# A change to a kernel

A Trainium2 kernel in raw Bass. Each change is traced through the code before it is run; then its result is given, and at the end why.

## The inputs

From the reference program:

~~~python
D_MODEL = 1024
BATCH = 1
SEQ = 256
DEPTH = 1
DEC_BATCH = 1
DEC_SEQ = 64
PAST_LEN = 128
CHUNK = 64
QBLOCK = 128
GLA_HEADS = 4
GLA_DK = D_MODEL // 8
GLA_DV = D_MODEL // 4
GLA_LOW_RANK = 16
GLA_TAU = 16.0
SB_HEADS = 16
SB_DH = D_MODEL // SB_HEADS
N_GROUPS = 4
EXPERTS_PER_GROUP = 8
N_EXPERTS = N_GROUPS * EXPERTS_PER_GROUP
TOP_K_IN_GROUP = 2
EXPERT_FF = D_MODEL // 2
DEEPNORM_ALPHA = (2.0 * DEPTH) ** 0.25
DEEPNORM_BETA = (8.0 * DEPTH) ** -0.25
LN_EPS = 1e-5
GLA_QK = GLA_HEADS * GLA_DK
GLA_V = GLA_HEADS * GLA_DV
SB_W = SB_HEADS * SB_DH
IN_SPLITS = (GLA_QK, GLA_QK, GLA_V, GLA_V, GLA_LOW_RANK, SB_W, SB_W, SB_W, D_MODEL, D_MODEL)
IN_WIDTH = sum(IN_SPLITS)
IN_OFFSETS = tuple(int(o) for o in np.cumsum(IN_SPLITS)[:-1])
kernel_name = "streaming_gla_stickbreak_hmoe"
~~~

The reference program's inputs, by name, type and shape:

~~~text
x_prompt: float32 [1, 256, 1024]
x_sample: float32 [1, 64, 1024]
cache_sb_k: float32 [1, 1, 128, 16, 64]
cache_sb_v: float32 [1, 1, 128, 16, 64]
state_gla: float32 [1, 1, 4, 128, 256]
c_prompt: float32 [1, 1024]
c_sample: float32 [1, 1024]
w_cond: float32 [1, 1024, 6144]
b_cond: float32 [1, 6144]
w_in: float32 [1, 1024, 8208]
w_gla_a2: float32 [1, 16, 512]
b_gla_a: float32 [1, 512]
gla_norm_g: float32 [1, 4, 256]
w_branch_a: float32 [1, 1024, 1024]
w_branch_b: float32 [1, 1024, 1024]
w_out: float32 [1, 1024, 1024]
ln1_g: float32 [1, 1024]
ln1_b: float32 [1, 1024]
w_group: float32 [1, 1024, 4]
b_group: float32 [1, 4]
w_router: float32 [1, 1024, 32]
b_router: float32 [1, 32]
w_exp_gate: float32 [1, 32, 1024, 512]
w_exp_up: float32 [1, 32, 1024, 512]
w_exp_down: float32 [1, 32, 512, 1024]
ln2_g: float32 [1, 1024]
ln2_b: float32 [1, 1024]
~~~

## The kernel

This version passes the check below. Parts that the changes do not touch are left out, as marked.

~~~python
from contextlib import ExitStack
import concourse.bass as bass
from concourse import mybir
F32 = mybir.dt.float32
F32R = mybir.dt.float32r
BF16 = mybir.dt.bfloat16
I32 = mybir.dt.int32
ALU = mybir.AluOpType
ACT = mybir.ActivationFunctionType
AXX = mybir.AxisListType.X
P = 128
D = 1024
KT = D // P
SEQ, DSEQ, PAST = 256, 64, 128
T = SEQ + DSEQ
TR = (128, 128, 64)
TC = (slice(0, 128), slice(128, 256), slice(256, 320))
GH, DK, DV = 4, 128, 256
SH, SD = 16, 64
RANK = 16
# ... lines 21 to 33 left out
CB = 512
CW = KT * CB
DENSE_RING = 2
HI_SLOT, COND_SLOT = 2, 3
RING = 9
# ... lines 39 to 44 stand in the diff
EXTRA = ("cr", "ct", "vat", "vbt")
def projection_groups():
    groups, chunks, turns = [], [], []
    def chunk(matrix, col, slot=None):
        if slot is None:
            slot = sum(c[2] < DENSE_RING for c in chunks) % DENSE_RING
        chunks.append((matrix, col, slot))
    def cond(c, slot=None):
        chunk("cond", c * CB, slot)
        groups.append(("cr", c, "act", len(chunks) - 1))
        turns.append(("ct", c, "act", None))
    def turned():
        groups.extend(turns)
        turns.clear()
# ... lines 59 to 65 stand in the diff
        if name in ("va", "vb"):
            turns.append((name + "t", i, "act", None))
    for n, c in enumerate(COND_ORDER):
        cond(c, n)
        turned()
    groups.append(("lra", 0, "act", None))
    for name, first, n in (("qa", 0, 4), ("ka", 512, 4), ("va", 1024, 8)):
        for i in range(n):
            project(name, i, "in", first)
    turned()
    for name, first in (("qb", 3088), ("kb", 4112), ("vb", 5136)):
        for i in range(KT):
            project(name, i, "in", first)
    turned()
    n = 0
    for name, first in (("ga", 2048), ("gta", 6160), ("gtb", 7184)):
        for i in range(KT):
            project(name, i, "in", first)
# ... lines 84 to 90 left out
    for c in range(2):
        chunk("out", c * CB, OUT_SLOTS[c])
    for n in range(6):
        groups.append(("out", n, "dve", len(chunks) - 2 + n % 2))
    return groups, chunks
GROUPS, DENSE = projection_groups()
ND = len(DENSE)
PROJ_BANKS = 3
PROJECTIONS = [n for n, g in enumerate(GROUPS) if g[0] not in EXTRA + ("lra", "out")]
def group_index(name, i):
    return [g[:2] for g in GROUPS].index((name, i))
def taken_count(upto, engine):
    return sum(g[2] == engine for g in GROUPS[:upto + 1])
def build(nc, a, out):
    ctx = ExitStack()
    with ctx:
        def sb(name, shape, dt=F32, stack=ctx):
            return stack.enter_context(nc.sbuf_tensor(name, shape, dt))
        def sem(name):
            return ctx.enter_context(nc.semaphore(name))
        ident = sb("ident", [P, P])
# ... lines 112 to 116 left out
        ident_b = sb("ident_b", [P, P], BF16)
        mask_sb = sb("mask_sb", [P, 512], BF16)
# ... lines 119 to 138 left out
        s0_ = ExitStack()
        w_lo = [sb(f"w_lo{i}", [P, KT, CB], F32R, s0_) for i in range(DENSE_RING)]
        w_hi = sb("w_hi", [P, KT, CB], F32R, s0_)
        s0_.close()
        ring = [sb(f"ring{i}", [P, CW]) for i in range(DENSE_RING + 1)]
        s1 = ExitStack()
        levels = sb("levels", [P, LEVELS, P], F32, s1)
        qa = sb("qa", [P, GH, T], F32, s1)
        ka = sb("ka", [P, GH, T], F32, s1)
# ... lines 148 to 150 left out
        va = sb("va", [P, 3, D], F32, s1)
# ... lines 152 to 154 left out
        s1_ = ExitStack()
        w_lra_hi = sb("w_lra_hi", [P, KT, RANK], F32R, s1_)
        s1_.close()
        mtmp = sb("mtmp", [P, 2, 512], F32, s1)
        mtmp_s = sb("mtmp_s", [DSEQ, GH, DSEQ], F32, s1)
        s1_ = ExitStack()
        out_lo = [sb(f"out_lo{i}", [P, KT, CB], F32R, s1_) for i in range(2)]
        s1_.close()
        h_hi = sb("h_hi", [P, KT, T], F32R, s1)
        on = sb("on", [P, 3, D], F32, s1)
        s1_ = ExitStack()
        h_lo1 = sb("h_lo1", [P, KT, T], F32R, s1_)
        s1_.close()
# ... lines 168 to 173 stand in the diff
        ab = [sb(f"ab{i}", [P, 512], F32, s1) for i in range(2)]
        s1_ = ExitStack()
        sp_lo = [sb(f"sp_lo{i}", [P, 512], F32R, s1_) for i in range(2)]
        s1_.close()
        sp_ = [sb(f"sp{i}", [P, 512], F32, s1) for i in range(2)]
        wgt = [sb(f"wgt{i}", [P, 512], F32, s1) for i in range(2)]
        s1_ = ExitStack()
        w_lra_lo = sb("w_lra_lo", [P, KT, RANK], F32R, s1_)
        s1_.close()
        w_lra = sb("w_lra", [P, KT, RANK], F32, s1)
        crow = sb("crow", [P, P], F32, s1)
        lraT = ab[1][0:32, 0:T]
        wa2 = sp_[1][0:32, :]
# ... lines 187 to 195 left out
        s1.close()
        s2 = ExitStack()
        s2_ = ExitStack()
        m_hi = sb("m_hi", [P, KT, T], F32R, s2_)
        m_lo = sb("m_lo", [P, KT, T], F32R, s2_)
        s2_.close()
# ... lines 202 to 206 left out
        s2_ = ExitStack()
        cond_slot = sb("cond_slot", [P, CW], F32, s2_)
# ... lines 209 to 211 left out
        s2_.close()
        oa_lo = sb("oa_lo", [P, KT, T], F32R, s2)
        kbtok = sb("kbtok", [P, 3, D], F32, s2)
        s2.close()
        s3 = ExitStack()
        for i in range(2):
            sb(f"unused{i}", [P, KT, T], F32, s3)
# ... lines 219 to 224 stand in the diff
        gf_rows = sb("gf_rows", [P, 2, D])
        ones_b = sb("ones_b", [P, P], BF16)
        tri_b = sb("tri_b", [P, P], BF16)
# ... lines 228 to 247 left out
        s4 = ExitStack()
        ln1 = sb("ln1", [P, 2, D], F32, s4)
        s4.close()
        xrow = [sb(f"xrow{i}", [P, CB]) for i in range(3)]
        xg = hf[:, 1, 0:CB].rearrange("p (q c s) -> p q c s", q=4, c=2)
        gs = hf[:, 0, 0:FF]
        ystage = [sb(f"ystage{i}", [P, CB]) for i in range(3)]
# ... lines 255 to 258 left out
        comb = [ring[3 + t // 2][:, (t % 2) * 2 * D:(t % 2 + 1) * 2 * D] for t in range(3)]
        ln2 = ring[5][:, 0:2 * D].rearrange("p (a d) -> p a d", a=2)
        ybuf = nc.dram_tensor("expert_rows", [4 * T, CB], F32, kind="Internal").ap()
        hbuf = nc.dram_tensor("expert_inputs", [2 * T, CB], F32, kind="Internal").ap()
        bank = [ctx.enter_context(nc.psum_tensor(f"bank{i}", [P, 512], F32)) for i in range(8)]
        names = """const_ready rows_in x_in lra_in misc_in vecs_in x1_in cols_t silu_ready mod_ready xn_ready xn_t xt_ready
            h_dve h_act h_pool hi_ready lo_ready lra_hi lra_lo h_moved ob_hi_ready ob_lo_ready cond_in
            proj_ready taken_act taken_dve xla_ps la_ready b_ps b_ready dec_ready exp_ready pd_ready lev_ps
# ... lines 267 to 270 left out
            flag_ready xr_ps pick_ready plan_ps plan_ready gfr_in gfr_ps gf_ready onehot_ready
            xg_t xg_ready gu_ps gs_ready hrow_ready he_t he_ready down_ps ys_ready scattered0
            scattered1 scattered2 index_ps weighted summed_pool gated_pool comb_in0 comb_in1 comb_in2 vcol_ready
# ... lines 274 to 280 stand in the diff
            def add(self, ins):
                self.n += 1
                return ins.then_inc(self.s, 1)
            def done(self):
                self.eng.wait_ge(self.s, self.n)
        def consumed(i):
            return S["proj_ready"], max(n for n, g in enumerate(GROUPS) if g[3] == i) + 1
        USED = ("gu_ps", "gu_ps", "down_ps")
        def arrived(i):
            slot = DENSE[i][2]
            return (S["cond_in"] if slot == COND_SLOT else chunk_in[slot]), 16 * sum(c[2] == slot for c in DENSE[:i + 1])
        def base(e):
            return 3 * (-e % 3)
        def expert_use(s, turn):
            before = sum(c[2] == s for c in DENSE) if s != COND_SLOT else 0
            return 16 * (before + turn + 1)
        USES = [len(range(b, E, 3)) for b in range(3)]
        SRC = {"cond": a["w_cond"][0], "in": a["w_in"][0], "ba": a["w_branch_a"][0], "bb": a["w_branch_b"][0],
               "out": a["w_out"][0]}
        def out_piece(q):
# ... lines 301 to 307 stand in the diff
            def expert_chunk(e, q, slot):
                s = chunk_in[slot]
                dst = ring[slot]
                if q < 2:
                    w = (a["w_exp_gate"], a["w_exp_up"])[q][0]
                    src = w[bass.ds(e, 1)].rearrange("e (p k) n -> p (e k n)", k=KT)
                    sp.dma_start(dst[:, :], src).then_inc(s, 16)
                else:
                    src = a["w_exp_down"][0][bass.ds(e, 1)].rearrange("e (p f) n -> p (e f n)", f=FT)
                    sp.dma_start(dst[:, :], src).then_inc(s, 16)
            sp.dma_start(rows[0:8, :], a["c_prompt"].rearrange("a (k p) -> (a k) p", p=P)).then_inc(S["rows_in"], 16)
            sp.dma_start(rows[8:16, :], a["c_sample"].rearrange("a (k p) -> (a k) p", p=P)).then_inc(S["rows_in"], 16)
            sp.dma_start(rows[16:64, :], a["b_cond"].rearrange("a (k p) -> (a k) p", p=P)).then_inc(S["rows_in"], 16)
# ... lines 321 to 326 stand in the diff
                    return group_index("ga", 0)
                return consumed(before[-1])[1] if before else 0
            for i in sorted(range(ND), key=freed):
                name, c0, slot = DENSE[i]
                before = [n for n in range(i) if DENSE[n][2] == slot]
                if before:
                    sp.wait_ge(*consumed(before[-1]))
                if slot == COND_SLOT and len(before) == 1:
                    sp.wait_ge(S["go_ps"], 6)
                    sp.wait_ge(S["st_ready"], 4)
                if slot in OUT_SLOTS:
                    sp.wait_ge(S["proj_ready"], group_index("bb", KT - 1) + 1)
                    sp.wait_ge(S["on_t"], KT)
                src = SRC[name].rearrange("(k p) n -> p k n", p=P)[:, :, c0:c0 + CB]
# ... lines 341 to 352 stand in the diff
            expert_chunk(1, 2, 8)
            expert_chunk(2, 0, 3)
            sp.wait_ge(S["hb_t"], 6)
            expert_chunk(2, 1, 4)
            with sp.Fori(0, E // 3 - 1) as it:
                for r in range(3):
                    for q in range(3):
                        sp.wait_ge(S[USED[q]], it * 3 + (r + 1))
                        expert_chunk(it * 3 + (3 + r), q, base(r) + q)
            for e in (30, 31):
                for q in range(3):
                    sp.wait_ge(S[USED[q]], e - 2)
                    expert_chunk(e, q, base(e) + q)
            sp.wait_ge(S["plan_ready"], 1)
            n_over = sp.value_load(plan_i[0:1, 2 * OVER:2 * OVER + 1], min_val=0, max_val=OVER)
            with sp.If(n_over > 0):
                with sp.Fori(0, n_over) as i:
                    e = sp.value_load(plan_i[0:1, bass.ds(i, 1)], min_val=0, max_val=E - 1)
                    for q in range(3):
                        sp.wait_ge(S[USED[q]], i + E)
                        expert_chunk(e, q, q)
# ... lines 374 to 377 left out
        def _(pool):
# ... lines 379 to 383 left out
            ch.add(pool.memset(ident[:, :], 0.0))
            ch.add(pool.memset(eps_col[:, :], EPS))
            ch.add(pool.memset(lraT, 1.0))
            ch.add(pool.memset(mv[:, :, :], 1.0))
            ch.add(pool.memset(silu_c[:, :, :], 0.0))
            select(ident[:, :], [[-1, P]], 0, 1, 1.0, ALU.not_equal)
            ch.done()
            pool.nop().then_inc(S["const_ready"], 1)
# ... lines 392 to 398 stand in the diff
            select(tri_strict[:, :], [[1, P]], -1, -1, 0.0)
            select(tri_tau[:, 0:P], [[1, P]], 0, -1, 0.0)
            for c in (0, 256):
                select(mask_sb[:, c:c + P], [[1, P]], -1, -1, NEG)
            select(mask_sb[:, 448:512], [[1, 64]], -1, -1, NEG)
            select(valid[:, 2:3], [[0, 1]], 63, -1, 0.0)
            select(levels[:, 0, :], [[-1, P]], 0, 1, 0.0, ALU.is_equal)
            for n in range(1, LEVELS):
                size = 2 ** n
                view = levels[:, n, :].rearrange("p (b c) -> p b c", c=size)
# ... lines 409 to 440 left out
            pool.nop().then_inc(S["const_ready"], 1)
            def rest(upto):
                while rests[0] < min(upto, len(PROJECTIONS)):
                    n = rests[0]
# ... lines 445 to 451 stand in the diff
            pool.wait_ge(S["lra_hi"], 1)
            pool.tensor_tensor(w_lra_lo[:, :, :], w_lra[:, :, :], w_lra_hi[:, :, :].bitcast(F32), ALU.subtract)\
                .then_inc(S["lra_lo"], 1)
            for k in range(1, KT, 2):
                pool.wait_ge(S["h_act"], k // 2 + 1)
# ... lines 457 to 462 stand in the diff
                if n < LEVELS - 1:
                    pool.tensor_tensor(acc[0:64, 2, :, 0:64], acc[0:64, 2, :, 0:64],
                                       mtmp_s[:, :, :], ALU.add)
# ... lines 466 to 469 left out
            rest(PROJECTIONS.index(group_index("bb", 0)) + 3)
# ... lines 471 to 475 left out
            rest(PROJECTIONS.index(group_index("ba", 0)) + 3)
            pool.dma_start(w_route[:, :, 0:NG], a["w_group"][0].rearrange("(k p) n -> p k n", p=P)).then_inc(S["x1_in"], 16)
            pool.dma_start(w_route[:, :, NG:NG + E], a["w_router"][0].rearrange("(k p) n -> p k n", p=P)).then_inc(S["x1_in"], 16)
            rest(PROJECTIONS.index(group_index("ba", 0)) + 4)
            pool.dma_start(b_route[:, 0:NG], a["b_group"][0].partition_broadcast(P)).then_inc(S["x1_in"], 16)
            pool.dma_start(b_route[:, NG:NG + E], a["b_router"][0].partition_broadcast(P)).then_inc(S["x1_in"], 16)
            rest(len(PROJECTIONS))
            pool.dma_start(ln1[:, 0, :], a["ln1_g"][0].partition_broadcast(P)).then_inc(S["vecs_in"], 16)
            pool.dma_start(ln1[:, 1, :], a["ln1_b"][0].partition_broadcast(P)).then_inc(S["vecs_in"], 16)
            def gate_diagonals(n):
# ... lines 486 to 488 left out
                pool.tensor_tensor(diag_f.rearrange("p (j i) -> p j i", j=4), ident[:, :].unsqueeze(1).to_broadcast([P, 4, P]),
# ... lines 490 to 544 left out
            for t in range(3):
                n = TR[t]
# ... lines 547 to 554 left out
        def _(act):
# ... lines 556 to 559 left out
            act.wait_ge(S["const_ready"], 1)
            act.dma_start(w_lra[:, :, :], a["w_in"][0].rearrange("(k p) n -> p k n", p=P)[:, :, 3072:3088]).then_inc(S["lra_in"], 16)
            act.dma_start(wa2[0:RANK, :], a["w_gla_a2"][0]).then_inc(S["lra_in"], 16)
            act.dma_start(wa2[RANK:RANK + 1, :], a["b_gla_a"]).then_inc(S["lra_in"], 16)
# ... lines 564 to 566 left out
            def take(name, i):
                n = g[0]
                assert GROUPS[n][:2] == (name, i)
                src = bank[n % PROJ_BANKS]
                act.wait_ge(S["proj_ready"], n + 1)
                if name == "cr":
                    ins = X.activation(crow[:, :], src[:, 0:P], ACT.Copy)
                elif name == "ct":
                    ins = X.activation(mod[:, 4 * i:4 * i + 4, :], src[:, 0:P].rearrange("p (m c) -> p m c", c=32)[:, :, 0:2],
                                       ACT.Copy)
                elif name == "lra":
                    ins = X.activation(lraT[0:RANK, :], src[0:RANK, 0:T], ACT.Copy)
                elif name == "qa":
                    ins = X.activation(qa[:, i, :], src[:, 0:T], ACT.Copy, scale=DK ** -0.5)
                elif name == "qb":
                    ins = X.activation(qb[:, i, :], src[:, 0:T], ACT.Copy, scale=SD ** -0.5)
                elif name == "ka":
                    ins = X.activation(ka[:, i, :], src[:, 0:T], ACT.Copy)
                elif name == "kb":
                    ins = X.activation(kb[:, i, 0:T], src[:, 0:T], ACT.Copy)
                elif name in ("va", "vb"):
                    ins = X.activation(vtmp[i % 2], src[:, 0:T], ACT.Copy)
                elif name in ("vat", "vbt"):
                    dst = va if name == "vat" else vb
                    X.activation(dst[:, 0:2, i * P:i * P + P], src[:, 0:2 * P].rearrange("p (t d) -> p t d", t=2), ACT.Copy)
                    ins = X.activation(dst[0:64, 2, i * P:i * P + P], src[0:64, 2 * P:3 * P], ACT.Copy)
                else:
                    dst = {"ga": ga, "gta": gta, "gtb": gtb}[name]
                    ins = X.activation(dst[:, i, :], src[:, 0:T], ACT.Copy)
                ins.then_inc(S["taken_act"], 1)
                g[0] += 1
                if n in PROJECTIONS:
                    high(PROJECTIONS.index(n) + 3)
            def extras():
                while GROUPS[g[0]][0] in EXTRA:
                    take(*GROUPS[g[0]][:2])
# ... lines 603 to 607 left out
            def take_cond(order):
                for c in order:
                    take("cr", c)
                    take("ct", c)
            take_cond(COND_ORDER[0:2])
            act.wait_ge(S["lra_in"], 48)
            X.activation(w_lra_hi[:, :, :], w_lra[:, :, :], ACT.Copy).then_inc(S["lra_hi"], 1)
            def modulate(k):
                for g_, c in ((0, slice(0, SEQ)), (1, slice(SEQ, T))):
# ... lines 617 to 624 left out
            take_cond(COND_ORDER[2:4])
# ... lines 626 to 629 left out
            def high(n):
                if n >= len(PROJECTIONS):
                    return
                i = GROUPS[PROJECTIONS[n]][3]
                c = slice((n % 4) * P, (n % 4 + 1) * P)
                act.wait_ge(*arrived(i))
                if n >= 4:
                    act.wait_ge(S["proj_ready"], PROJECTIONS[n - 4] + 1)
                raw = ring[DENSE[i][2]][:, :].rearrange("p (k n) -> p k n", k=KT)
                X.activation(w_hi[:, :, c], raw[:, :, c], ACT.Copy).then_inc(S["hi_ready"], 1)
# ... lines 640 to 644 left out
            take("lra", 0)
            for i in range(4):
                take("qa", i)
# ... lines 648 to 662 stand in the diff
            def level_exp(n):
                act.wait_ge(S["dec_ready"], n)
                c = T if n < 7 else SEQ
                X.activation(pd[n % 2][:, :, 0:c], pd[n % 2][:, :, 0:c], ACT.Exp).then_inc(S["exp_ready"], 1)
            second = [("qb", i) for i in range(8)] + [("kb", i) for i in range(8)] + [("vb", i) for i in range(8)]
            for i, (name, j) in enumerate(second):
                take(name, j)
                extras()
                if i % 2 == 1 and i // 2 < LEVELS:
                    level_exp(i // 2 + 1)
                if i == 19:
                    act.wait_ge(S["lev_ps"], LEVELS + 1)
# ... lines 675 to 679 left out
            act.wait_ge(S["taken_act"], taken_count(group_index("vbt", 7), "act"))
# ... lines 681 to 712 left out
            for j in range(KT + 1):
# ... lines 714 to 720 left out
                while done < min(len(gates), (j + 1) * 3):
                    take(*gates[done])
                    extras()
                    done += 1
            assert GROUPS[g[0]][0] == "bb"
            first = PROJECTIONS.index(g[0])
            act.wait_ge(S["proj_ready"], g[0])
# ... lines 728 to 730 left out
            high(first + 3)
# ... lines 732 to 734 left out
            high(first + 4)
            X.activation(gta[:, :, :], gta[:, :, :], ACT.Sigmoid).then_inc(S["sig_ready"], 1)
            for j in range(KT):
                if j >= 2:
                    high(first + 3 + j)
# ... lines 740 to 744 left out
            def high_out(q):
                raw, hi, _ = out_piece(q)
                act.wait_ge(*arrived(ND - 2 + q // 4))
                act.wait_ge(S["proj_ready"], group_index("ba", 3 if q < 4 else q) + 1)
                X.activation(hi, raw, ACT.Copy).then_inc(S["wo_hi"], 1)
            for j in range(KT):
                if j < 5:
                    high(first + KT + 3 + j)
# ... lines 753 to 759 left out
            def modulated(t, c):
                g_, m = t // 2, TR[t]
                act.wait_ge(S["norm_t"], 2 * t + c + 1)
                for j in range(4):
                    k = 4 * c + j
                    last = X.activation(h2T[:, k, TC[t]], bank[NORM_BANKS[t][c]][:, j * P:j * P + m], ACT.Identity,
                                        bias=mod[:, 24 + k, g_:g_ + 1], scale=mod[:, 32 + k, g_:g_ + 1])
                last.then_inc(S["h2_act"], 1)
            def modulated_rows(n):
                t, c = divmod(n, 2)
                act.wait_ge(S["hb_t"], n + 1)
                dst = hf[0:TR[t], t, :].rearrange("r (b p q) -> r p b q", b=2, q=4)[:, 64 * c:64 * c + 64]
                X.activation(dst, bank[ROW_BANKS[n % 3]][0:TR[t], :].rearrange("r (p b q) -> r p b q", b=2, q=4), ACT.Copy)\
                    .then_inc(S["hb_ready"], 1)
                if c:
                    act.wait_ge(S["hb_ready"], n + 1)
                    act.dma_start(hbuf[2 * P * t:2 * P * t + 2 * TR[t], :].rearrange("(p c) d -> p (c d)", c=2),
                                  hf[0:TR[t], t, :]).then_inc(S["hf_out"], 16)
# ... lines 778 to 832 left out
            for t in range(3):
                m = TR[t]
# ... lines 835 to 841 left out
            for i, t in enumerate(LAST_ORDER):
                act.wait_ge(S["fin_ready"], i + 1)
                dst = out["y_prompt"][0][t * P:t * P + P, :] if t < 2 else out["y_sample"][0]
                act.dma_start(dst, x1[0:TR[t], t, :]).then_inc(S["stored"], 16)
            act.wait_ge(S["stored"], 16 * 5)
        @block.tensor
        def _(pe):
            mm = nc.tensor.matmul
            cur = [0]
            def chunk():
                while DENSE[cur[0]][0] != "cond":
                    cur[0] += 1
                i = cur[0]
                pe.wait_ge(*arrived(i))
                cur[0] += 1
                return (cond_slot if DENSE[i][2] == COND_SLOT else ring[DENSE[i][2]])[:, :].rearrange("p (k n) -> p k n", k=KT)
            pe.wait_ge(S["const_ready"], 1)
            pe.wait_ge(S["rows_in"], 64)
            nc.tensor.transpose(bank[7][:, 0:72], rows[0:72, :], ident[0:72, 0:72]).then_inc(S["cols_t"], 1)
            g = [0]
            def free_bank():
                n = g[0]
                if n >= PROJ_BANKS:
                    who = GROUPS[n - PROJ_BANKS][2]
                    pe.wait_ge(S["taken_act" if who == "act" else "taken_dve"], taken_count(n - PROJ_BANKS, who))
                return bank[n % PROJ_BANKS]
# ... lines 868 to 876 stand in the diff
                                  stop=(k == KT - 1), skip_group_check=True)
                close(last)
            def cond_turn():
                n = max(i for i in range(g[0]) if GROUPS[i][0] == "cr")
                pe.wait_ge(S["taken_act"], taken_count(n, "act"))
                b = free_bank()
                close(nc.tensor.transpose(b[:, 0:P], crow[:, :], ident[:, :]))
            def extras():
                while GROUPS[g[0]][0] in EXTRA:
                    name, i = GROUPS[g[0]][:2]
                    {"cr": cond_rows, "ct": cond_turn}.get(name, lambda: value_turn(name, i))()
            def value_turn(name, i):
                pe.wait_ge(S["taken_act"], taken_count(group_index(name[:2], i), "act"))
                b = free_bank()
                for t in range(3):
                    last = nc.tensor.transpose(b[0:TR[t], t * P:t * P + P], vtmp[i % 2][:, TC[t]], ident[:, :])
                close(last)
            pe.wait_ge(S["silu_ready"], 1)
            cond_rows()
            cond_turn()
            pe.wait_ge(S["xn_ready"], 3)
            for k in range(KT):
                for t in range(2):
                    c = (k % 2) * SEQ + t * P
                    last = nc.tensor.transpose(bank[3 + k // 2][:, c:c + P], xn[:, t, k * P:k * P + P], ident[:, :])
                if k % 2:
                    last.then_inc(S["xn_t"], 1)
            for k in range(KT):
# ... lines 905 to 912 stand in the diff
                    if first:
                        pe.wait_ge(S["h_pool" if k % 2 else "h_dve"], k // 2 + 1)
                    if ready:
                        pe.wait_ge(S[ready], k + 1)
# ... lines 917 to 940 stand in the diff
                extras()
            pe.wait_ge(S["la_ready"], 3)
            for h in range(GH):
                b = bank[3 + h]
                hs = slice(h * DK, h * DK + DK)
# ... lines 946 to 952 left out
            def level(n):
                lhs, rhs = (ka, qa) if n == 0 else (pd[n % 2], pd[n % 2])
                if n:
                    pe.wait_ge(S["pd_ready"], n)
                else:
                    pe.wait_ge(S["b_ready"], 1)
                if n == LEVELS:
                    for h in range(GH):
                        last = mm(bank[6][:, h * P:h * P + P], lhs[:, h, TC[0]], rhs[:, h, TC[1]], start=True, stop=True)
                    last.then_inc(S["lev_ps"], 1)
                    return
                if n:
                    pe.wait_ge(S["lev_taken"], n)
                for h in range(GH):
                    for t in range(2):
                        last = mm(bank[3 + t][:, h * P:h * P + P], lhs[:, h, TC[t]], rhs[:, h, TC[t]], start=True, stop=True)
                    if n < 7:
                        last = mm(bank[5][0:64, h * 64:h * 64 + 64], lhs[:, h, SEQ:T], rhs[:, h, SEQ:T], start=True, stop=True)
                last.then_inc(S["lev_ps"], 1)
            def second(i):
                feat(h_hi, h_lo1)
# ... lines 974 to 981 stand in the diff
                n = TR[t]
                for h in range(GH):
                    last = nc.tensor.transpose(bank[3 + t][0:n, h * P:h * P + P], ke[:, h, TC[t]], ident[:, :])
                last.then_inc(S["ke_t"], 1)
            pe.wait_ge(S["misc_in"], 64)
            for j in range(KT):
                last = nc.tensor.transpose(bank[6 + j // 4][:, (j % 4) * P:(j % 4 + 1) * P],
                                           ck[j // 4][:, (j % 4) * P:(j % 4 + 1) * P], ident[:, :])
# ... lines 990 to 992 left out
            for p in range(2):
                b = bank[6 + p]
                for h in (2 * p, 2 * p + 1):
                    c = slice((h % 2) * DV, (h % 2 + 1) * DV)
                    hv = slice(h * DV, h * DV + DV)
                    for t in range(2):
                        last = mm(b[:, c], ket[:, t, h * DK:h * DK + DK], va[:, t, hv], start=(t == 0), stop=(t == 1))
                last.then_inc(S["st_ps"], 1)
            for p in range(2):
                b = bank[3 + p]
                for h in (2 * p, 2 * p + 1):
                    c = slice((h % 2) * DV, (h % 2 + 1) * DV)
                    last = mm(b[:, c], ket[0:64, 2, h * DK:h * DK + DK], va[0:64, 2, h * DV:h * DV + DV], start=True, stop=True)
                last.then_inc(S["st_ps"], 1)
            pe.wait_ge(S["lev_added"], LEVELS - 1)
            pe.wait_ge(S["qe_ready"], 1)
            for n in range(6):
# ... lines 1010 to 1017 left out
                for h in (2 * p, 2 * p + 1):
                    c = slice((h % 2) * DV, (h % 2 + 1) * DV)
                    hv = slice(h * DV, h * DV + DV)
                    if t == 0:
                        last = mm(b[:, c], acc[:, 0, h, :], va[:, 0, hv], start=True, stop=True)
                    elif t == 1:
                        mm(b[:, c], cross[:, h, :], va[:, 0, hv], start=True, stop=False)
                        last = mm(b[:, c], acc[:, 1, h, :], va[:, 1, hv], start=False, stop=True)
                    else:
                        mm(b[0:64, c], acc[0:64, 2, h, 0:64], va[0:64, 2, hv], start=True, stop=False)
                        last = mm(b[0:64, c], pd[1][:, h, 0:DSEQ], s0[:, h, :], start=False, stop=True)
                last.then_inc(S["go_ps"], 1)
            def scores(j):
                heads = [(bank[4 + h % 4], slice(64 * (h % 2), 64 * (h % 2) + 64)) for h in (2 * j, 2 * j + 1)]
# ... lines 1032 to 1035 left out
                for z, r in heads:
                    mm(z[:, :], ident_b[:, :], mask_sb[:, :], start=True, stop=False, skip_group_check=True)
                for z, r in heads:
                    mm(z[:, 0:256], kb[r, j, 0:128], qb[r, j, 0:256], start=False, stop=False, skip_group_check=True)
                for z, r in heads:
                    mm(z[:, 256:384], kb[r, j, 128:256], qb[r, j, 128:256], start=False, stop=False, skip_group_check=True)
                for z, r in heads:
                    mm(z[:, 384:448], ckT[r, j, :], qb[r, j, SEQ:T], start=False, stop=False, skip_group_check=True)
                for z, r in heads:
                    mm(z[:, 448:512], kb[r, j, SEQ:T + 64], qb[r, j, SEQ:T], start=False, stop=True, skip_group_check=True)\
                        .then_inc(S["z_ready"], 1)
            def rest(h):
                z, s = bank[4 + h % 4], (sp_hi[h % 2], sp_lo[h % 2])
                pe.wait_ge(S["sp_ready"], h + 1)
                for part in s:
                    mm(z[:, :], tri_r[:, :], part[:, :], start=False, stop=False, skip_group_check=True)
                for i, part in enumerate(s):
                    mm(z[:, 128:256], ones_r[:, :], part[:, 256:384], start=False, stop=False, skip_group_check=True)
                    last = mm(z[:, 384:448], ones_r[:, :], part[:, 448:512], start=False, stop=(i == 1), skip_group_check=True)
                last.then_inc(S["rest_ready"], 1)
            def attend(j):
                b = bank[3]
                heads = [(slice(64 * (h % 2), 64 * (h % 2) + 64), slice(h * SD, h * SD + SD), wgt[h % 2])
# ... lines 1059 to 1068 left out
                for r, hd, w in heads:
                    mm(b[r, 256:T], cv[:, hd], w[:, 384:448], start=False, stop=False, skip_group_check=True)
                for r, hd, w in heads:
# ... lines 1072 to 1077 stand in the diff
                    scores(j)
                if j >= 2:
                    attend(j - 2)
                if 1 <= j <= KT:
                    rest(2 * j - 2)
                    rest(2 * j - 1)
# ... lines 1084 to 1087 left out
            def turn_keys(n):
# ... lines 1089 to 1094 left out
                for j in range(4):
                    last = nc.tensor.transpose(b[0:TR[t], j * P:j * P + P], kb[:, 4 * c + j, TC[t]], ident[:, :])
# ... lines 1097 to 1106 left out
            for i in range(KT):
# ... lines 1108 to 1119 left out
                for t in range(3):
                    n = TR[t]
                    last = nc.tensor.transpose(bank[3 + i % 2][:, TC[t]], on[0:n, t, i * P:i * P + P], ident[0:n, 0:n])
# ... lines 1123 to 1127 left out
            for n in range(6):
                t, c = divmod(n, 2)
                b = free_bank()[0:TR[t], :]
                if n < 2:
                    pe.wait_ge(S["wo_lo"], 4 + 4 * c)
                for k in range(KT):
                    if n == 0:
                        pe.wait_ge(S["m_lo_ready"], k + 1)
                    mm(b, m_hi[:, k, TC[t]], out_hi[c][:, k, :], start=(k == 0), stop=False)
                    mm(b, m_lo[:, k, TC[t]], out_hi[c][:, k, :], start=False, stop=False)
                    last = mm(b, m_hi[:, k, TC[t]], out_lo[c][:, k, :], start=False, stop=(k == KT - 1))
                close(last)
            def turn_modulated(n):
# ... lines 1141 to 1144 left out
                for j in range(4):
                    last = nc.tensor.transpose(b[0:TR[t], j * P:j * P + P], h2T[:, 4 * c + j, TC[t]], ident[:, :])
                last.then_inc(S["hb_t"], 1)
            def turn_norm(t):
                m = TR[t]
# ... lines 1150 to 1152 left out
                for c in range(2):
                    for j in range(4):
                        k = 4 * c + j
                        last = nc.tensor.transpose(bank[NORM_BANKS[t][c]][:, j * P:j * P + m],
                                                   x2n[0:m, t, k * P:k * P + P], ident[0:m, 0:m])
                    last.then_inc(S["norm_t"], 1)
            def logits(t):
                for k in range(KT):
# ... lines 1161 to 1169 stand in the diff
            pe.wait_ge(S["taken_dve"], taken_count(group_index("out", 5), "dve"))
            idle_products(bank[1], 8)
            pe.wait_ge(S["h2_act"], 2)
# ... lines 1173 to 1178 left out
            idle_products(bank[1], 6)
# ... lines 1180 to 1184 left out
            def index(n):
# ... lines 1186 to 1188 left out
                for t in range(3):
                    m = TR[t]
                    last = mm(bank[5][:, 0:2], onehot[0:m, t, :], vcol[0:m, t, :], start=(t == 0), stop=(t == 2))
                last.then_inc(S["index_ps"], 1)
            idle_products(bank[3], 16)
# ... lines 1194 to 1200 left out
            idle_products(bank[3], 4)
# ... lines 1202 to 1211 left out
            def turn_rows(n, b, uses):
# ... lines 1213 to 1216 left out
                for q in range(4):
                    last = nc.tensor.transpose(bank[2][:, q * P:q * P + P], quarters[:, q, :], ident[:, :])
                last.then_inc(S["xg_t"], 1)
            def gate_up(n, s, turn):
                pe.wait_ge(S["xg_ready"], n + 1)
                pe.wait_ge(chunk_in[s], turn(s))
                pe.wait_ge(chunk_in[s + 1], turn(s + 1))
                for k in range(KT):
                    for q in range(2):
                        last = mm(bank[1][64 * q:64 * q + 64, :], xg[:, k % 4, k // 4, :],
                                  ring[s + q][:, k * FF:k * FF + FF], start=(k == 0), stop=(k == KT - 1),
                                  skip_group_check=True)
                last.then_inc(S["gu_ps"], 1)
            def turn_hidden(n):
# ... lines 1231 to 1234 left out
                for f in range(FT):
                    last = nc.tensor.transpose(bank[6][:, f * SLOTS:(f + 1) * SLOTS], quarters[:, f, :],
                                               ident[0:SLOTS, 0:SLOTS])
                last.then_inc(S["he_t"], 1)
            def down(n, s, turn):
                pe.wait_ge(S["he_ready"], n + 1)
                pe.wait_ge(chunk_in[s + 2], turn(s + 2))
                if not isinstance(n, int) or n:
                    pe.wait_ge(S["ys_ready"], n)
                for f in range(FT):
                    for c in range(2):
                        last = mm(bank[3][64 * c:64 * c + 64, :], he[:, f, :],
                                  ring[s + 2][:, f * D + c * CB:f * D + c * CB + CB], start=(f == 0),
# ... lines 1248 to 1260 left out
            idle_products(bank[3], 16)
# ... lines 1262 to 1293 left out
        def _(dve):
# ... lines 1295 to 1301 left out
            def reciprocal(n, i0, count):
                r, q, h = (a_[:, i0:i0 + count] for a_ in (rstd, newton, half_var))
                dve.wait_ge(S["rstd_ready"], n)
                ch.add(V.tensor_scalar(h, mv[:, i0:i0 + count, 1], EPS, -0.5, ALU.add, ALU.mult))
                ch.add(V.reciprocal(r, r))
                ch.done()
                if count == 1:
# ... lines 1309 to 1316 left out
            dve.wait_ge(S["const_ready"], 1)
            dve.wait_ge(S["x_in"], 32)
            for t in range(3):
                last = tile_stats(t, xt[0:TR[t], t, :], TR[t])
# ... lines 1321 to 1324 left out
            for t in range(3):
                n = TR[t]
                V.tensor_scalar(xn[0:n, t, :], xt[0:n, t, :], mv[0:n, t, 0:1], rstd[0:n, t:t + 1], ALU.subtract,
                                ALU.mult).then_inc(S["xn_ready"], 1)
            def take_mod(first, n):
                ch.done()
                for g_ in range(2):
                    ch.add(V.tensor_tensor(mod[:, first:first + n, g_], mod[:, first:first + n, g_],
                                           cols[:, 16 + first:16 + first + n], ALU.add))
# ... lines 1334 to 1344 left out
            for j in range(2):
                dve.wait_ge(S["taken_act"], taken_count(group_index("ct", 2 + j), "act"))
                ch.done()
                for first in (4 * j, KT + 4 * j):
                    ch.add(V.tensor_tensor(mod[:, first:first + 4, :], mod[:, first:first + 4, :],
                                           cols[:, 16 + first:20 + first].unsqueeze(2).to_broadcast([P, 4, 2]), ALU.add))
                ch.done()
                first = KT + 4 * j
# ... lines 1353 to 1364 left out
            for t in range(3):
                n = TR[t]
                dve.wait_ge(S["exp_ready"], t + 1)
                V.scalar_tensor_tensor(out=la[0:n, t, :], in0=bank[3 + t][0:n, :], scalar=0.0, in1=la[0:n, t, :],
                                       op0=ALU.min, op1=ALU.subtract).then_inc(S["la_ready"], 1)
# ... lines 1370 to 1380 left out
            def log_decay(n):
                bl, br, mid = halves(bt, n)
                dl, dr, _ = halves(pd[n % 2], n)
# ... lines 1384 to 1386 left out
                V.tensor_tensor(dr, br, mid.to_broadcast(list(br.shape)), ALU.subtract).then_inc(S["dec_ready"], 1)
            def decayed(n):
                dl, dr, _ = halves(pd[n % 2], n)
# ... lines 1390 to 1409 left out
            dve.wait_ge(S["const_ready"], 2)
            dve.wait_ge(S["b_ready"], 1)
            dve.wait_ge(S["taken_act"], taken_count(group_index("ka", 3), "act"))
# ... lines 1413 to 1423 left out
            V.tensor_tensor(ke[:, :, :], ke[:, :, :], ka[:, :, :], ALU.mult).then_inc(S["ke_ready"], 1)
# ... lines 1425 to 1427 left out
            for t in range(3):
                dve.wait_ge(S["ke_t"], t + 1)
                V.tensor_copy(ket[0:TR[t], t, :], bank[3 + t][0:TR[t], :]).then_inc(S["ket_ready"], 1)
# ... lines 1431 to 1462 left out
            def soft_sum(h):
# ... lines 1464 to 1472 left out
                V.tensor_tensor(sp_lo[h % 2][:, :], sp, hi.bitcast(F32), ALU.subtract).then_inc(S["sp_ready"], 1)
# ... lines 1474 to 1491 left out
            def take_keys(n):
                t, c = divmod(n, 2)
                dve.wait_ge(S["kb_t"], n + 1)
                V.tensor_copy(kbtok[0:TR[t], t, c * 512:c * 512 + 512], bank[5 + n % 3][0:TR[t], :]).then_inc(S["kb_tok"], 1)
# ... lines 1496 to 1502 left out
            dve.wait_ge(S["taken_act"], taken_count(group_index("ct", 11), "act"))
# ... lines 1504 to 1516 left out
            def out_rest(q):
                dve.wait_ge(S["wo_hi"], q + 1)
                raw, hi, lo = out_piece(q)
                V.tensor_tensor(lo, raw, hi.bitcast(F32), ALU.subtract).then_inc(S["wo_lo"], 1)
# ... lines 1521 to 1531 left out
            for j in range(KT):
                n = g0 + j
                dve.wait_ge(S["proj_ready"], n + 1)
# ... lines 1535 to 1548 left out
            for j in range(KT):
                n = g0 + KT + j
                dve.wait_ge(S["proj_ready"], n + 1)
# ... lines 1552 to 1563 left out
            def residual(t, c):
                m, n, h = TR[t], g0 + 2 * KT + 2 * t + c, slice(c * 512, c * 512 + 512)
                dve.wait_ge(S["proj_ready"], n + 1)
# ... lines 1567 to 1583 left out
            def mixed(t, n):
# ... lines 1585 to 1587 left out
                tile_stats(3 + t, x1[0:TR[t], t, :], TR[t]).then_inc(S["nrm_sum"], 1)
            def normed(t, n):
                m = TR[t]
                reciprocal(n, 3 + t, 1)
                V.tensor_scalar(x2n[0:m, t, :], x1[0:m, t, :], mv[0:m, 3 + t, 0:1], rstd[0:m, 3 + t:4 + t],
                                ALU.subtract, ALU.mult).then_inc(S["norm_ready"], 1)
# ... lines 1594 to 1631 left out
            V.tensor_tensor(r4[0][:, :, :], gl, wide(r1[:, 0, :], NG), ALU.subtract).then_inc(S["ex_in"], 1)
# ... lines 1633 to 1642 left out
            V.tensor_tensor(r1[:, 4, :], r1[:, 2, :], r1[:, 1, :], ALU.subtract).then_inc(S["ex_in"], 1)
# ... lines 1644 to 1651 left out
            def one_hots(n, e, shift):
# ... lines 1653 to 1659 left out
                else:
                    V.tensor_scalar(pcol[:, :], src, shift, None, ALU.subtract).then_inc(S["pcol_ready"], 1)
# ... lines 1662 to 1773 left out
~~~

## The check

Each version is built for the chip and then run in the instruction-level simulator with its race detector on. The run must end, and the outputs must be finite and agree with the reference within bounds. A version can fail by a data race, a semaphore race, a deadlock, NaN or inf, wrong values, a read of memory that it has not written, or a refusal by the build. The simulator fills memory that was never written with NaN and refuses most reads of bytes that still belong to an earlier tile.

## Change 1, to the kernel above

~~~diff
--- before.py
+++ after.py
@@ -39,6 +39,7 @@
 LAST_ORDER = (0, 2, 1)
 LEVELS = 8
 OUT_SLOTS = (7, 8)
+EXTRA_SLOT = RING
 NORM_BANKS = ((3, 4), (5, 6), (3, 4))
 ROW_BANKS = (7, 2, 6)
 COND_ORDER = (0, 2, 1, 3)
@@ -59,7 +60,7 @@
     weight = {}
     def project(name, i, matrix, first, engine="act"):
         if i % 4 == 0:
-            chunk(matrix, first + i * P)
+            chunk(matrix, first + i * P, EXTRA_SLOT if (name, i) == ("va", 0) else None)
             weight[0] = len(chunks) - 1
         groups.append((name, i, engine, weight[0]))
         turned()
@@ -168,6 +169,12 @@
         obT = sb("obT", [P, KT, T], F32, s1)
         ckT = sb("ckT", [P, KT, P], F32, s1)
         cv = sb("cv", [P, D], F32, s1)
+        s1_ = ExitStack()
+        w_lo.append(sb("w_lo2", [P, KT, CB], F32R, s1_))
+        s1_.close()
+        s1_ = ExitStack()
+        extra = sb("extra", [P, CW], F32, s1_)
+        s1_.close()
         qb = sb("qb", [P, KT, T], F32, s1)
         kb = sb("kb", [P, KT, T + 64], F32, s1)
         vb = sb("vb", [P, 3, D], F32, s1)
@@ -219,6 +226,8 @@
         h2T = sb("h2T", [P, KT, T], F32, s3)
         s3.close()
         ring += [sb(f"ring{i}", [P, CW]) for i in range(DENSE_RING + 1, RING)]
+        ring.append(extra)
+        w_lo_of = {0: w_lo[0], 1: w_lo[1], EXTRA_SLOT: w_lo[2]}
         x1 = sb("x1", [P, 3, D])
         hf = sb("hf", [P, 3, D])
         x2n = hf
@@ -274,7 +283,7 @@
             pcol_ready fin_ready stored act_chain dve_chain pool_chain gla_stored rstd_ready nrm_sum pe_passed
             pool_passed""".split()
         S = {n: sem(n) for n in names}
-        chunk_in = [sem(f"chunk_in{i}") for i in range(RING)]
+        chunk_in = [sem(f"chunk_in{i}") for i in range(RING + 1)]
         class Chain:
             def __init__(self, eng, s):
                 self.eng, self.s, self.n = eng, s, 0
@@ -301,7 +310,7 @@
             c, cols_ = q // 4, slice(q % 4 * P, q % 4 * P + P)
             raw = ring[OUT_SLOTS[c]][:, :].rearrange("p (k n) -> p k n", k=KT)
             return raw[:, :, cols_], out_hi[c][:, :, cols_], out_lo[c][:, :, cols_]
-        out_hi = (w_lo[0], w_hi)
+        out_hi = (w_lo[1], w_hi)
         block = ctx.enter_context(nc.Block())
         @block.sync
         def _(sp):
@@ -321,6 +330,8 @@
             sp.dma_start(rows[64:72, :], a["gla_norm_g"].rearrange("a h (j p) -> (a h j) p", p=P)).then_inc(S["rows_in"], 16)
             def freed(i):
                 before = [n for n in range(i) if DENSE[n][2] == DENSE[i][2]]
+                if DENSE[i][2] == EXTRA_SLOT:
+                    return freed(i - 1)
                 if DENSE[i][2] in OUT_SLOTS:
                     return group_index("bb", KT - 1) + 1
                 if DENSE[i][2] == COND_SLOT and len(before) == 1:
@@ -341,12 +352,12 @@
                 dst = cond_slot if slot == COND_SLOT else ring[slot]
                 sp.dma_start(dst[:, :].rearrange("p (k n) -> p k n", k=KT), src).then_inc(arrived(i)[0], 16)
             sp.wait_ge(S["proj_ready"], group_index("ba", KT - 1) + 1)
-            expert_chunk(0, 1, 1)
+            expert_chunk(0, 0, 0)
             expert_chunk(2, 2, 5)
             sp.wait_ge(S["stored"], 32)
             expert_chunk(1, 0, 6)
             sp.wait_ge(*consumed(ND - 2))
-            expert_chunk(0, 0, 0)
+            expert_chunk(0, 1, 1)
             expert_chunk(1, 1, 7)
             sp.wait_ge(*consumed(ND - 1))
             expert_chunk(0, 2, 2)
@@ -392,7 +403,7 @@
             for t, v in ((ones[:, :], 1.0), (neg_ones[:, :], -1.0),
                          (neg_tri[:, :], -1.0), (tri_strict[:, :], 1.0), (tri_tau[:, :], 1.0 / TAU),
                          (ident_b[:, :], 0.0), (mask_sb[:, :], 0.0), (valid[:, :], 1.0),
-                         (levels[:, :, :], 1.0), (kb[:, :, T:T + 64], 0.0)):
+                         (levels[:, :, :], 1.0)):
                 ch.add(pool.memset(t, v))
             select(ident_b[:, :], [[-1, P]], 0, 1, 1.0, ALU.not_equal)
             select(neg_tri[:, :], [[-1, P]], 0, 1, 0.0)
@@ -445,7 +456,7 @@
                     slot, c = DENSE[GROUPS[PROJECTIONS[n]][3]][2], slice((n % 4) * P, (n % 4 + 1) * P)
                     raw = ring[slot][:, :].rearrange("p (k n) -> p k n", k=KT)
                     pool.wait_ge(S["hi_ready"], n + 1)
-                    pool.tensor_tensor(w_lo[slot][:, :, c], raw[:, :, c], w_hi[:, :, c].bitcast(F32), ALU.subtract)\
+                    pool.tensor_tensor(w_lo_of[slot][:, :, c], raw[:, :, c], w_hi[:, :, c].bitcast(F32), ALU.subtract)\
                         .then_inc(S["lo_ready"], 1)
                     rests[0] += 1
             rests = [0]
@@ -457,6 +468,9 @@
                 pool.tensor_tensor(h_lo1[:, k, :], htmp[k], h_hi[:, k, :].bitcast(F32), ALU.subtract)\
                     .then_inc(S["h_pool"], 1)
             second = PROJECTIONS.index(group_index("qb", 0))
+            rest(second)
+            pool.wait_ge(S["proj_ready"], group_index("va", 3) + 1)
+            pool.memset(kb[:, :, T:T + 64], 0.0)
             for n in range(1, LEVELS):
                 rest(second + 2 * n + 5)
                 pool.wait_ge(S["lev_taken"], n + 1)
@@ -648,15 +662,16 @@
             for t in range(3):
                 act.wait_ge(S["xla_ps"], t + 1)
                 ch.add(X.activation(la[0:TR[t], t, :], bank[3 + t][0:TR[t], :], ACT.Abs))
+                if t < 2:
+                    take("ka", t)
             ch.done()
             for t in range(3):
                 ch.add(X.activation(la[0:TR[t], t, :], la[0:TR[t], t, :], ACT.Exp, scale=-1.0))
             ch.done()
-            take("ka", 0)
+            take("ka", 2)
             for t in range(3):
                 X.activation(la[0:TR[t], t, :], la[0:TR[t], t, :], ACT.Ln, bias=1.0).then_inc(S["exp_ready"], 1)
-            for i in range(1, 4):
-                take("ka", i)
+            take("ka", 3)
             for i in range(KT):
                 take("va", i)
                 extras()
@@ -868,9 +883,14 @@
             def close(ins):
                 g[0] += 1
                 ins.then_inc(S["proj_ready"], 1)
-            def cond_rows():
+            def idle_products(b, count):
+                for _ in range(count):
+                    mm(b[:, :], ident_b[:, :], mask_sb[:, :], start=True, stop=True)
+            def cond_rows(idle=0):
+                b = free_bank()
+                for _ in range(idle):
+                    mm(b[:, 0:P], ident[:, :], ident[:, :], start=True, stop=True)
                 w = chunk()
-                b = free_bank()
                 for k in range(KT):
                     for m in range(4):
                         last = mm(b[32 * m:32 * m + 32, 0:P], silu_c[:, k, :], w[:, k, m * P:m * P + P], start=(k == 0),
@@ -905,8 +925,8 @@
                 c = (k % 2) * SEQ + (k // 2) * DSEQ
                 last = nc.tensor.transpose(bank[7][:, c:c + DSEQ], xn[0:DSEQ, 2, k * P:k * P + P], ident[0:DSEQ, 0:DSEQ])
             last.then_inc(S["xn_t"], 1)
-            for c in COND_ORDER[1:]:
-                cond_rows()
+            for idle in (0, 6, 10):
+                cond_rows(idle)
                 cond_turn()
             def three(b, c, hi, lo, x_hi, x_lo, first=False, ready=None):
                 for k in range(KT):
@@ -917,24 +937,28 @@
                     mm(b, hi[:, k, c], x_hi[:, k, :], start=(k == 0), stop=False)
                     mm(b, hi[:, k, c], x_lo[:, k, :], start=False, stop=False)
                     last = mm(b, lo[:, k, c], x_hi[:, k, :], start=False, stop=(k == KT - 1))
+                    if first and k:
+                        idle_products(bank[6], 1)
                 return last
             def feat(x_hi, x_lo, ready=None):
                 n = PROJECTIONS.index(g[0])
                 b = free_bank()
                 pe.wait_ge(S["lo_ready"], n + 1)
-                close(three(b[:, 0:T], slice((n % 4) * P, (n % 4 + 1) * P), w_hi, w_lo[DENSE[GROUPS[g[0]][3]][2]], x_hi, x_lo,
+                close(three(b[:, 0:T], slice((n % 4) * P, (n % 4 + 1) * P), w_hi, w_lo_of[DENSE[GROUPS[g[0]][3]][2]], x_hi, x_lo,
                             ready=ready))
             pe.wait_ge(S["lra_lo"], 1)
+            pe.wait_ge(S["const_ready"], 2)
             b = free_bank()
             close(three(b[0:RANK, 0:T], slice(0, RANK), w_lra_hi, w_lra_lo, h_hi, h_lo1, first=True))
+            idle_products(bank[6], 3)
             for i in range(4):
                 feat(h_hi, h_lo1)
             pe.wait_ge(S["taken_act"], taken_count(group_index("lra", 0), "act"))
             pe.wait_ge(S["const_ready"], 2)
-            for t in range(3):
-                mm(bank[3 + t][0:TR[t], :], lraT[0:RANK + 1, TC[t]], wa2[0:RANK + 1, :], start=True, stop=True)\
-                    .then_inc(S["xla_ps"], 1)
-            for i in range(4):
+            for t in range(4):
+                if t < 3:
+                    mm(bank[3 + t][0:TR[t], :], lraT[0:RANK + 1, TC[t]], wa2[0:RANK + 1, :], start=True, stop=True)\
+                        .then_inc(S["xla_ps"], 1)
                 feat(h_hi, h_lo1)
             for i in range(4):
                 feat(h_hi, h_lo1)
@@ -974,8 +998,8 @@
                 extras()
             for i in range(24):
                 second(i)
-                if i % 2 == 1 and i // 2 <= LEVELS:
-                    level(i // 2)
+                if i % 2 == 0 and 1 <= i // 2 <= LEVELS + 1:
+                    level(i // 2 - 1)
             pe.wait_ge(S["ke_ready"], 1)
             pe.wait_ge(S["lev_taken"], LEVELS + 1)
             for t in range(3):
@@ -1072,6 +1096,7 @@
                     last = mm(b[r, 256:T], vb[:, 2, hd], w[:, 448:512], start=False, stop=True, skip_group_check=True)
                 last.then_inc(S["o_ready"], 1)
             done = 0
+            idle_products(bank[3], 10)
             pe.wait_ge(S["h_moved"], 1)
             for j in range(KT + 2):
                 if j < KT:
@@ -1161,9 +1186,6 @@
                     last = mm(bank[0][0:TR[t], 40 * t:40 * t + NG + E], h2T[:, k, TC[t]], w_route[:, k, :], start=(k == 0),
                               stop=(k == KT - 1), skip_group_check=True)
                 last.then_inc(S["lg_ps"], 1)
-            def idle_products(b, count):
-                for _ in range(count):
-                    mm(b[:, :], ident_b[:, :], mask_sb[:, :], start=True, stop=True)
             pe.wait_ge(S["x1_in"], 96)
             turn_norm(0)
             turn_norm(1)
~~~

### Trace

1. Hunks in order.
- `EXTRA_SLOT = RING` = 9. The chunk of ("va", 0) goes to slot 9 instead of the dense alternation.
- New SBUF views `w_lo2` and `extra`, placed in the s1 region after `cv`. Both are opened and closed, so `qb, kb, vb...` overlay them.
- `ring.append(extra)` makes index 9; `w_lo_of` is a dict; `chunk_in` has RING+1 semaphores.
- `out_hi` becomes `(w_lo[1], w_hi)`. `freed` gets a branch for slot 9. Expert chunks (0,0,0) and (0,1,1) swap places.
- The Pool kb pad memset moves behind `rest(second)` and a `proj_ready` wait.
- ACT interleaves the ka takes. PE gets idle products in banks 3 and 6 and in cond banks, its xla matmuls are interleaved, and `level` shifts.

2. Dense chunk sequence. COND_ORDER holds four cond chunks at slots 0 to 3; slots 0 and 1 are below DENSE_RING, 2 is HI_SLOT and 3 is COND_SLOT. `chunk` with slot None counts prior chunks with slot < 2. After cond the count is 2: qa→0, ka→1, va0→9, va4→0 (count 4), qb0→1, qb4→0, kb0→1, kb4→0, vb0→1, vb4→0, ga0→1, ga4→0, gta→1,0, gtb→1,0. Later groups sit in left-out lines; by the same alternation they continue from slot 1. If those are ba and bb with two chunks each, the last dense chunk uses slot 0. Previously qa0, ka1, va0, va1, qb0, ... ended at slot 1. Parity is flipped, which matches the swap of `out_hi` and of the expert chunks. Slot 2 as a cond chunk loads `ring[2]`.

3. Who uses slot 9? `arrived`: `chunk_in[9]`, 16·1. `before` is empty, so the load issues with no `consumed` wait. `freed(i)` returns `freed(i-1)`, that of ka (slot 1: consumed by cond chunk 1). `sorted` is stable, so va0 follows ka directly. Do `extra`'s bytes have an earlier tenant? It shares bytes with qb, kb and vb, and the old kb pad memset, an early Pool writer, is exactly what moved. `w_lo2` (KT·CB·4 = 16 KiB) and `extra` (16 KiB) start at one address, because the first ExitStack closes before the second opens.

4. Does `w_lo2` overlap `extra`? `s1_.close()` after `w_lo.append(...)`, then `extra` allocates at the same offset, both [P, 4096] in 4-byte elements. Pool writes `w_lo_of[9][:, :, c] = raw[:, :, c] - w_hi[:, :, c]`, with raw being `ring[9]`. This is an in-place subtraction on identical addresses, as slot 0's `w_lo0` is over `ring0` under the same open-close pattern, though `w_hi` over `ring2` shows the order w_lo0, w_lo1, w_hi. ACT reads raw for `w_hi` and increments `hi_ready`, and Pool waits for it. Equal placement closes it.

5. qb over extra/w_lo2: qb is 8·320·4 = 10240 B; kb is 8·384·4 = 12288 B. Extra's 16384 B covers qb and the first 6144 B of kb, which is rows k 0 to 3. PE reads w_lo2 in va 0..3. ACT writes qb in `take("qb", i)` after `proj_ready` ≥ qb's index + 1, later than va3, and PE matmuls complete in order. Pool's pad memset waits on `group_index("va", 3) + 1`. Closed on both engines.

6. Does the pad memset reach PE's reads? `scores` reads `kb[r, j, SEQ:T + 64]`, pad included. Formerly `const_ready` 2 ordered it. Now the memset has no increment of its own. Later Pool instructions do increment: `lo_ready` from `rest(second + 2n + 5)` follows on Pool. PE waits `lo_ready` ≥ n+1 in every `feat`. Pool lo_ready number second+7 comes after the memset on the Pool queue, but is completion ordered? The Trainium skill calls the GpSimd queue strict FIFO, and also says that consecutive Pool instructions are no barrier between Q7 cores: a core starts N+1 after finishing its share of N. An instruction completes only when all eight cores are done, so a later one's completion implies every core finished the memset. PE's wait on the later `lo_ready` therefore covers it.

7. Pool progress: `rest(second)` needs `hi_ready` ≥ second = 16. ACT's `high(n+3)` is issued in `take`, so the loop gets there as PE advances. Then Pool waits for va3's `proj_ready` before lo_ready 17. PE's va3 is feat index 11 and needs lo_ready 12. Pool has given 16, which needs hi 16, i.e. `high(15)` after the take of projection 12 (va4). `high(15)` waits for projection 11. PE's feat 12 needs lo 13. Closed. Feat 16 (qb0) needs lo 17, given after the memset, by `rest(second+7)`. `rest(second+7)` needs hi through second+6, from the take of projection second+3: PE's feats up to there need only lo_ready ≤ second+4, posted one by one. No cycle.

8. Level shift. `level(n)` now follows second(2n+2): n=0 at i=2, n=8 at i=18. Previously level n came after second(2n+1). Pool's n=1 iteration does `rest(second+7)` and then waits `lev_taken` ≥ 2, i.e. level(1) taken, which PE issues after second(4). second(4) needs lo second+5, provided. Iteration n=2: `rest(second+9)`, then `lev_taken` 3 needs level(2) after second(6), lo second+7, provided by iteration 1. In general iteration n requires second(2n+2), lo second+2n+3, against second+2n+5 given. ACT: level_exp(i//2+1) after taking second i (odd); PE level(1) needs pd_ready 1, from exp 1 at ACT i=1, after take of second(1). At i=7, exp 4 waits dec_ready 4; PE level(4) comes after second(10). ACT at i=19 waits `lev_ps` ≥ 9: level(8) runs after second(18). PE's second(19) precedes it in no way. Closed.

9. Interleaved ka and xla. PE order: qa0-3, then xla0, ka0, xla1, ka1, xla2, ka2, ka3, va. ACT: wait xla 1, Abs, take ka0; xla 2, Abs, take ka1; xla 3, Abs; take ka2; Ln; take ka3. PE ka1 needs the bank of three groups back (qa2), already taken; ka3 needs ka0 taken. `high(n+3)` in takes: ka0 is projection 4, high(7). ka3 needs lo 8, high(7): after ka0's take. Fine. The `ch.done()` after three Abs adds still covers them.

10. The xla matmuls use banks 3 to 5; `first=True` idle products use bank 6. Idle products read `ident_b` and `mask_sb`; `const_ready` 2 is now waited before the lra group. Does that wait depend on PE? Pool's second const section precedes its `lra_lo` work in program order and the `lra_lo` wait comes first anyway. Bank 6 holds what at that moment? `xn` transposes go to `bank[3 + k // 2]`, k up to 7, so bank 6 holds k=6 and 7. Whether `modulate` (ACT) and DVE's h path read them while the lra group waits `h_pool`/`h_dve` depends on lines left out.

11. Is bank 6 free at the first idle product? It is issued under `if first and k`, at k=1, after waiting for `h_pool` ≥ 1 (k=1). Which instructions read bank 6, and when, is in lines left out. If the modulation reads bank 6, then when PE has only seen k=1's remainder, that of k=6 and 7 may still be reading or not begun. Yet a read order could differ: the printed `h_moved` and `h_act` belong to later or per-k signals. Printed Pool loop: `pool.wait_ge(S["h_act"], k // 2 + 1)` for k = 1, 3, 5, 7 in turn, so h_act counts the odd k and h_pool 1 means only k=1 is through. With modulation in k order, that of k=6 comes after k=1.

12. Could something make all of modulation precede? `pe.wait_ge(S["lra_lo"], 1)` depends on `w_lra_hi`, which ACT produces before `modulate` is defined, so it brings no order with it. The chain of cond rows: `taken_act` for "ct" of the third cond chunk, via `free_bank` of the lra group, covers only the groups up to three back; where `take_cond(COND_ORDER[2:4])` stands among the modulations is in left-out lines. Could ACT read the banks before the cond data, for instance a copy into SBUF with `xt_ready`? The names list has `xn_t xt_ready`, and lines 617 to 624 and 626 to 629 and DVE 1334 to 1344 and 1353 to 1364 are left out. A `xt_ready` semaphore and the `htmp` view suggest that the transposed x may be moved out of PSUM, in which case bank 6 would be free early. The printed lines do not settle it.

13. Other idle uses. `cond_rows(idle)`: `free_bank` before the idles, writing its own bank, then `start=True` on the real products per 32-row strip; same engine, in order, overwritten. `idle_products(bank[3], 10)` before `scores`: bank 3 was last used by the `go_ps` outputs or the state products; the wait on `h_moved` follows it. PE's p loop for go uses left-out banks. Whether the readers of bank 3 (`st_ps` from `bank[3 + p]`) are already waited on depends on lines 1010 to 1017, not shown. The other bank-6 call, `idle_products(bank[6], 3)` after lra, comes after all eight k waits.

14. Weighing. Slot parity, the in-place w_lo2, the kb pad and the level order all hold. The riskiest accesses are the bank 6 idle products at k=1 against the reads of transposed k=6 and 7, and bank 3 before `scores`; their deciding lines are left out. For bank 6, the existence of `xt_ready` and the deliberately chosen `k` guard point to the banks being emptied before `h_pool` 1. The forecast is a pass, with a PSUM data race as the main alternative.

Verdict before the run: it passes the check (chance of passing: 62 in 100).

### Result

The version passed the check. It also gave the right result on a Trainium2 chip.

## Why change 1 passed

A near version failed with a data race:

~~~text
RaceCondition: Single-core race (core 0)
WRITE(w_lo0) without proper synchronization with prior op READ(w_lo0) which is PE instruction #2811, but this WRITE is only synchronized with PE instructions through #2808.
Prior Instruction I-4968 :  PE Matmult out=[dt.float32@bank0_set:[[512, 128], [1, 320]]] in=[dt.float32r@oa_hi_set:[[2560, 128], [1, 320]], dt.float32r@w_lo0_set:[[4096, 128], [1, 128]]] start_tensor_calc=False stop_tensor_calc=False tile_size=(128, 128) tile_position=(0, 0) 
[cut]
~~~

From that version to this one:

~~~diff
--- before.py
+++ after.py
@@ -311,5 +311,5 @@
             raw = ring[OUT_SLOTS[c]][:, :].rearrange("p (k n) -> p k n", k=KT)
             return raw[:, :, cols_], out_hi[c][:, :, cols_], out_lo[c][:, :, cols_]
-        out_hi = (w_lo[0], w_hi)
+        out_hi = (w_lo[1], w_hi)
         block = ctx.enter_context(nc.Block())
         @block.sync
@@ -353,10 +353,10 @@
                 sp.dma_start(dst[:, :].rearrange("p (k n) -> p k n", k=KT), src).then_inc(arrived(i)[0], 16)
             sp.wait_ge(S["proj_ready"], group_index("ba", KT - 1) + 1)
-            expert_chunk(0, 1, 1)
+            expert_chunk(0, 0, 0)
             expert_chunk(2, 2, 5)
             sp.wait_ge(S["stored"], 32)
             expert_chunk(1, 0, 6)
             sp.wait_ge(*consumed(ND - 2))
-            expert_chunk(0, 0, 0)
+            expert_chunk(0, 1, 1)
             expert_chunk(1, 1, 7)
             sp.wait_ge(*consumed(ND - 1))
~~~

The easiest place to break it was the reuse of a `w_lo` buffer as the high half of the output weights. Moving ("va", 0) to `EXTRA_SLOT` takes one chunk out of the alternation, so every later chunk of that alternation swaps between slots 0 and 1. The message agrees for ba: a matmul on `oa_hi` is still reading `w_lo0` after the point synchronised.

Apart from the arrival of its chunk, `high_out` waits, for q < 4, only on `group_index("ba", 3 if q < 4 else q) + 1`. So `out_hi[0]` must be the buffer whose reads end with ba 3. By the alternation ba 0 to 3 now sit in slot 1 and ba 4 to 7 in slot 0. `out_hi = (w_lo[1], w_hi)` follows that.

The near version kept `w_lo[0]`. ACT's write was ordered through PE #2808, while #2811 still read `w_lo0`; three matmuls per k make #2811 likely the `lo` product of ba 4 at k = 0. That the writer is ACT's `high_out` comes from the code; the message as printed does not name the writing engine.

The expert swap belongs with it: `w_lo[1]`, on the bytes of `ring[1]`, now holds the high half of the first output chunk, so `expert_chunk(0, 1, 1)` must follow `consumed(ND - 2)`, while slot 0 is free once ba is done. A version with only the `out_hi` line changed was not run.

The trace in hindsight. The forecast was right. One detail is false: steps 1 and 3 count `vb` among the buffers over `extra`, but by the sizes in step 5 its 16384 B end inside `kb`, and `vb` starts 22528 B in. Nothing else in the trace rests on it. Step 2 came nearest to the deciding point: it recounted the alternation to "the last dense chunk uses slot 0" and noted that this "matches the swap of `out_hi`". It did not quote the wait in `high_out`, which makes the swap necessary, and it rested on left-out lines for ba and bb; the message bears its slot out.

Steps 4 to 9 hold when recounted: 6144 B is four kb rows of 1536 B, second = 16, level(8) follows second(18).

Steps 10 to 13 left banks 6 and 3 open on left-out lines, and step 14's appeal to `xt_ready` was a guess. The pass settles both doubts for the race detector, and one right chip result does not show how the banks are ordered.

To carry over. When a chunk leaves an alternating ring, recompute the slot of every later chunk, then check each buffer named by a fixed index against the wait that frees it, here `out_hi` against the ba wait in `high_out` and the expert loads into slots 0 and 1.
